# A change to a kernel

A Trainium2 kernel in Tile for eight cores. Each change is traced through the code before it is run; then its result is given, and at the end why.

## The inputs

From the reference program:

~~~python
D_MODEL = 1024
BATCH = 1
SEQ = 256
DEPTH = 2
GRID_W = 64
N_FOURIER_GROUPS = 4
FOURIER_GROUP_DIM = D_MODEL // N_FOURIER_GROUPS
N_HEADS = 16
HEAD_DIM = D_MODEL // N_HEADS
WIN_H_MAX = 8
WIN_W = 16
D_FF_DENSE = 2816
N_EXPERTS = 8
TOP_K = 2
D_FF_EXPERT = 3584
MOE_BLOCK = 256
RMS_EPS = 1e-6
N_EVEN = (DEPTH + 1) // 2
N_ODD = DEPTH // 2
kernel_name = "hybrid_fnet_natten_moe_encoder"
_drawn_inputs = setup_float32
def setup_float32(seed: int = 0) -> dict:
    key = jax.random.key(0)
    ks = jax.random.split(key, 20)
    def w(k, shape, fan_in):
        return jax.random.normal(k, shape, jnp.float32) * (fan_in ** -0.5)
    return {
        "x": jax.random.normal(ks[0], (BATCH, SEQ, D_MODEL), jnp.float32),
        "norm_mix": 1.0 + 0.02 * jax.random.normal(ks[1], (DEPTH, D_MODEL), jnp.float32),
        "norm_ffn": 1.0 + 0.02 * jax.random.normal(ks[2], (DEPTH, D_MODEL), jnp.float32),
        "fourier_w_in": w(ks[3], (N_EVEN, D_MODEL, D_MODEL), D_MODEL),
        "fourier_w_out": w(ks[4], (N_EVEN, D_MODEL, D_MODEL), D_MODEL),
        "nat_w_qkv": w(ks[5], (N_ODD, D_MODEL, 3 * D_MODEL), D_MODEL),
        "nat_rpb": 0.1 * jax.random.normal(ks[6], (N_ODD, N_HEADS, 2 * WIN_H_MAX - 1, 2 * WIN_W - 1), jnp.float32),
        "nat_w_o": w(ks[7], (N_ODD, D_MODEL, D_MODEL), D_MODEL),
        "ffn_w_gate": w(ks[8], (N_EVEN, D_MODEL, D_FF_DENSE), D_MODEL),
        "ffn_w_up": w(ks[9], (N_EVEN, D_MODEL, D_FF_DENSE), D_MODEL),
        "ffn_w_down": w(ks[10], (N_EVEN, D_FF_DENSE, D_MODEL), D_FF_DENSE),
        "router_w": w(ks[11], (N_ODD, D_MODEL, N_EXPERTS), D_MODEL),
        "router_b": 0.01 * jax.random.normal(ks[12], (N_ODD, N_EXPERTS), jnp.float32),
        "expert_w_gate": w(ks[13], (N_ODD, N_EXPERTS, D_MODEL, D_FF_EXPERT), D_MODEL),
        "expert_w_up": w(ks[14], (N_ODD, N_EXPERTS, D_MODEL, D_FF_EXPERT), D_MODEL),
        "expert_w_down": w(ks[15], (N_ODD, N_EXPERTS, D_FF_EXPERT, D_MODEL), D_FF_EXPERT),
        "final_norm": 1.0 + 0.02 * jax.random.normal(ks[16], (D_MODEL,), jnp.float32),
    }
def setup_float32(seed=0):
    import zlib
    import numpy as np
    out = dict(_drawn_inputs(seed))
    spreads = {}
    factors = {'router_b': 4.34, 'final_norm': 2.865}
    for name, (base, spread) in spreads.items():
        noise = np.random.default_rng([zlib.crc32(name.encode()), seed]).standard_normal(out[name].shape)
        drawn = base * np.exp(spread * noise) if base else spread * noise
        out[name] = __import__('jax').numpy.asarray(drawn.astype(out[name].dtype))
    for name, factor in factors.items():
        out[name] = (out[name] * factor).astype(out[name].dtype)
    return out
def setup_inputs():
    return {k: jnp.asarray(v).astype(jnp.bfloat16) for k, v in setup_float32(0).items()}
~~~

## The kernel

This version passes the check below.

~~~python
import ml_dtypes
import numpy as np
from contextlib import ExitStack
import concourse.bass as bass
from concourse import mybir
BF = mybir.dt.bfloat16
F32 = mybir.dt.float32
AF = mybir.ActivationFunctionType
ALU = mybir.AluOpType
AX = mybir.AxisListType
ET = mybir.EngineType
GROUPS = [list(range(8))]
EPS = 1e-6
NEG = -1.0e30
CAP = 96
SUB = 96
REST = 256 - CAP
NFT = 28
ALL = ("core_a", "core_b", "hbm")
def input_shard_spec():
    return {
        "fourier_w_in": (None, None, ALL),
        "fourier_w_out": (None, ("core_a", "core_b"), None),
        "nat_w_o": (None, ALL, None),
        "nat_rpb": (None, ALL, None, None),
        "ffn_w_gate": (None, None, ALL),
        "ffn_w_up": (None, None, ALL),
        "ffn_w_down": (None, ALL, None),
        "expert_w_gate": (None, ALL, None, None),
        "expert_w_up": (None, ALL, None, None),
        "expert_w_down": (None, ALL, None, None),
    }
C_ID, C_SG, C_G, C_U, C_M01, C_NEG, C_IOTA, C_F, C_T, C_Q, C_N = 0, 128, 130, 258, 386, 450, 514, 610, 738, 770, 898
def _consts():
    c = np.zeros((128, C_N), np.float32)
    p = np.arange(128)
    c[:, C_ID:C_ID + 128] = np.eye(128)
    half, t, q2, l = p // 64, (p // 32) % 2, (p // 16) % 2, p % 16
    q = half * 2 + q2
    c[:, C_G:C_G + 128] = (t[:, None] == t[None]) & (l[:, None] == l[None])
    c[:, C_U:C_U + 128] = p[:, None] < p[None]
    c[:, C_SG] = 1.0 - 2.0 * (p % 2)
    col = p % 64
    st = np.clip(col - 8, 0, 48)
    kc = np.arange(64)
    inw = (kc[None] >= st[:, None]) & (kc[None] < st[:, None] + 16)
    c[:, C_M01:C_M01 + 64] = -1.0 * inw
    c[:, C_NEG:C_NEG + 64] = np.where(inw, 0.0, -NEG)
    c[:, C_IOTA:C_IOTA + SUB] = np.arange(SUB)[None]
    c[:, C_F:C_F + 128] = (p[:, None] // 64 == p[None] // 64) & (p[:, None] % 64 == 63 - p[None] % 64)
    c[p, C_T + t * 16 + l] = q == 0
    c[0:4, C_Q:C_Q + 128] = np.arange(4)[:, None] == q[None]
    return c.astype(ml_dtypes.bfloat16)
def _dft():
    k = np.arange(256)
    ang = 2.0 * np.pi * ((k[:, None] * k[None]) % 256) / 256.0
    co, si = np.cos(ang) / 16.0, np.sin(ang) / 16.0
    return np.concatenate([co[:, :128], si[:, :128]], 1).astype(ml_dtypes.bfloat16)
class Kern:
    def __init__(self, tc, ins, outs):
        self.tc, self.nc, self.ins, self.outs = tc, tc.nc, ins, outs
        self.gate = None
        self.half = None
    def dep(self, inst, on):
        self.tc.add_manual_dep(getattr(inst, "ins", inst), getattr(on, "ins", on).name,
                               mybir.DependencyInfo(mybir.DependencyClass.Sync, mybir.DependencyReason.DATA),
                               reason="queue order")
    def load(self, out, in_, eng=None):
        d = (eng or self.nc.sync).dma_start(out=out, in_=in_)
        if self.gate is not None:
            self.dep(d, self.gate)
            self.gate = None
        return d
    def stream(self, n):
        while n > 0 and self.todo:
            kind, i, j = self.todo[0]
            if kind == "d":
                f0, f1 = self.dsp[i][j:j + 2]
                src = self.ins["expert_w_down"][0, 0, f0 * 128:f1 * 128, i * 256:(i + 1) * 256].rearrange("(k p) f -> p k f", p=128)
                nk = f1 - f0
            else:
                src = self.ins["expert_w_gate" if kind == "g" else "expert_w_up"][0, 0, :, i * 256:(i + 1) * 256].rearrange("(k p) f -> p k f", p=128)
                nk = 8
            if self.half is None:
                self.ch[kind, i, j] = self.ring()[:, :nk * 256].rearrange("p (k f) -> p k f", f=256)
                k0 = 0
            else:
                k0 = self.half
            k1 = k0 + nk // 2 if n == 0.5 and k0 == 0 else nk
            self.load(self.ch[kind, i, j][:, k0:k1], src[:, k0:k1])
            self.half = None if k1 == nk else k1
            n -= (k1 - k0) / nk
            if k1 == nk:
                self.todo.pop(0)
    def warm(self, n, ps=None):
        if ps is None:
            ps = self.pp.tile([128, 512], F32, name="ps")
        for _ in range(n):
            self.nc.tensor.matmul(ps[:], self.wsrc[:, :128], self.wsrc[:], start=True, stop=True)
    def rstd(self, ssq_ap, name):
        nc = self.nc
        n = ssq_ap.shape[-1]
        ms = self.sm.tile([128, 2], F32, name="ms" + name)
        r = self.sm.tile([128, 2], F32, name="r" + name)
        nc.vector.tensor_scalar(ms[:, :n], ssq_ap, 1.0 / 1024.0, EPS, ALU.mult, ALU.add)
        if n == 1:
            nc.vector.memset(r[:, 1:2], 1.0)
        self.powi = nc.gpsimd.tensor_tensor(r[:, :n], ms[:, :n], self.mhalf[:, :n], ALU.pow)
        return r
    def a2a_start(self, cc, sem, recv, part, half=None):
        src = part[:] if half is None else part[:, half]
        if half is None:
            src = src.rearrange("s h t f -> s (h t f)")
            dst = recv[:]
            nj = 8
        else:
            src = src.rearrange("s t f -> s (t f)")
            dst = recv[half * 64:(half + 1) * 64, :, :]
            nj = 4
        return cc.remote_dma_broadcast_einops(dst, src, remote_sem=sem,
                                              rearrange="R (S p) (j f) -> S (j p) R f", sizes={"j": nj})
    def residual(self, hsrc, ident):
        ps = [self.pp.tile([128, 512], F32, name="ps") for _ in range(2)]
        for a in range(2):
            self.nc.tensor.matmul(ps[a][:, :128], ident, hsrc[:, a * 128:(a + 1) * 128], start=True, stop=False)
        return ps
    def sum_recv(self, ps, recv):
        for a in range(2):
            for r in range(8):
                self.nc.tensor.matmul(ps[a][:, :128], self.cst[:, C_ID:C_ID + 128], recv[:, r, a * 128:(a + 1) * 128], start=False, stop=r == 7)
        return [ps[a][:, :128] for a in range(2)]
    def sum_recv_t(self, ps, recv):
        for a in range(2):
            for r in range(8):
                self.nc.tensor.matmul(ps[a][:, :128], recv[:, r, a * 128:(a + 1) * 128], self.cst[:, C_ID:C_ID + 128], start=False, stop=r == 7)
        return [ps[a][:, :128] for a in range(2)]
    def reduce_scatter(self, part, nwarm, first=None, mid=None, both=False):
        nc, tc = self.nc, self.tc
        recv = self.xp.tile([128, 2176], BF, name="xch", bufs=3)[:, :2048].rearrange("p (r f) -> p r f", r=8)
        with tc.collective(replica_groups=GROUPS, shared_outs=[recv], sems=1) as cc:
            (sem,) = cc.sems
            inc = self.a2a_start(cc, sem, recv, part, 0)
            inc += self.a2a_start(cc, sem, recv, part, 1)
            cc.wait_inc(sem, inc, acquire=[recv])
        if both:
            tok = [self.pp.tile([128, 512], F32, name="ps") for _ in range(2)]
            ps = self.big[:2]
        else:
            ps = [self.pp.tile([128, 512], F32, name="ps") for _ in range(2)]
        for a in range(2):
            hs = slice(a * 128, (a + 1) * 128)
            if first is not None:
                nc.tensor.matmul(ps[a][:, :128], first[:, hs], self.cst[:, C_ID:C_ID + 128], start=True, stop=False)
            else:
                nc.tensor.matmul(ps[a][:, :128], self.identf[:], self.hT[:, hs], start=True, stop=False)
            if both:
                nc.tensor.matmul(tok[a][:, :128], self.hT[:, hs], self.identf[:], start=True, stop=False)
        if mid is not None:
            mid()
        self.warm(nwarm, self.big[3])
        if both:
            y = self.sum_recv(tok, recv)
            return y, self.sum_recv_t(ps, recv)
        return self.sum_recv_t(ps, recv)
    def scale_sumsq(self, y, g, out, name):
        nc = self.nc
        sq = self.wk.tile([128, 256], BF, name="sq")
        ssq = self.sm.tile([128, 2], F32, name="ssq" + name)
        for a in range(2):
            hs = slice(a * 128, (a + 1) * 128)
            nc.vector.tensor_tensor(out[:, hs], y[a], g[:, hs], ALU.mult)
            nc.scalar.activation(sq[:, hs], y[a], AF.Square, accum_out=ssq[:, a:a + 1])
        return ssq
    def tok_sum(self, ssq):
        ps = self.pp.tile([128, 512], F32, name="ps")
        for a in range(2):
            self.nc.tensor.matmul(ps[:, :1], self.gf[:], ssq[:, a:a + 1], start=a == 0, stop=a == 1)
        return ps[:, :1]
    def keep(self, y):
        for a in range(2):
            self.nc.scalar.copy(self.h[:, a * 128:(a + 1) * 128], y[a])
    def norm_gather(self, y, g, name, nw):
        nc, tc = self.nc, self.tc
        mine = self.xp.tile([128, 256], BF, name="mine", bufs=2)
        sq = self.wk.tile([128, 256], BF, name="sq")
        for a in range(2):
            hs = slice(a * 128, (a + 1) * 128)
            nc.vector.tensor_tensor(mine[:, hs], y[a], g[:, hs], ALU.mult)
            nc.scalar.activation(sq[:, hs], y[a], AF.Square)
        for a in range(2):
            nc.scalar.copy(self.hT[:, a * 128:(a + 1) * 128], y[a])
        sv = sq[:].rearrange("c (a h t q p) -> c a h q t p", a=2, h=2, t=2, q=2)
        pw = self.pp.tile([128, 512], F32, name="ps")
        for i in range(8):
            nc.tensor.matmul(pw[0:1, :32].rearrange("o (t p) -> o t p", t=2), self.onesb[:, 0:1], sv[:, i // 4, (i // 2) % 2, i % 2], start=i == 0, stop=i == 7)
        rr = self.sm.tile([1, 2, 32], F32, name="rr" + name)
        nc.vector.tensor_scalar(rr[:, 0, :], pw[0:1, :32], 1.0 / 1024.0, EPS, ALU.mult, ALU.add)
        self.gate = nc.gpsimd.tensor_tensor(rr[:, 1, :], rr[:, 0, :], self.mhalf[0:1, :], ALU.pow)
        self.warm(3)
        rrow = self.sm.tile([1, 2, 32], BF, name="rrow" + name)
        nc.vector.tensor_copy(rrow[:, 0, :], rr[:, 1, :])
        nc.vector.tensor_tensor(rrow[:, 1, :], rr[:, 1, :], rrow[:, 0, :], ALU.subtract)
        ev = self.xp.tile([128, 2176], BF, name="xch", bufs=3)[:, :2048].rearrange("p (r f) -> p r f", r=8)
        rall = self.xp.tile([1, 8, 2, 32], BF, name="rall" + name)
        with tc.collective(replica_groups=GROUPS, shared_outs=[ev, rall[:]], sems=2, stream="gather") as cc:
            inc = cc.remote_dma_broadcast_einops(ev, mine[:], remote_sem=cc.sems[0], repeat="R p f -> S p R f")
            inc2 = cc.remote_dma_broadcast_einops(rall[:].rearrange("o r c f -> o r (c f)"), rrow[:].rearrange("o c f -> o (c f)"), remote_sem=cc.sems[1], repeat="R p f -> S p R f")
            self.rtrig = cc.last_trigger
            cc.wait_inc(cc.sems[0], inc, acquire=[ev])
            cc.wait_inc(cc.sems[1], inc2, acquire=[rall[:]])
        self.warm(nw)
        e = ev.rearrange("c r (a h t q p) -> c a h q t r p", a=2, h=2, t=2, q=2)
        def hT(k):
            q, a = k // 2, k % 2
            return e[:, a, q // 2, q % 2]
        return hT, rall
    def rbcast(self, rall):
        nc = self.nc
        ps = self.pp.tile([128, 512], F32, name="ps")
        for c in range(2):
            nc.tensor.matmul(ps[:, :256], self.ones1[:], rall[:, :, c, :].rearrange("o r (t p) -> o t r p", t=2), start=c == 0, stop=c == 1)
        rb = self.wk.tile([128, 256], F32, name="rbc")
        nc.scalar.copy(rb[:], ps[:, :256])
        return rb
    def evac(self, i, out, in_):
        if i % 2 == 0:
            return self.nc.vector.tensor_copy(out, in_)
        return self.nc.scalar.copy(out, in_)
    def silu_mul(self, out, g, u, shape):
        nc = self.nc
        th = self.wk.tile(shape, F32, name="th", bufs=2)
        nc.scalar.activation(th[:], g, AF.Tanh, scale=0.5)
        nc.vector.scalar_tensor_tensor(th[:], th[:], 1.0, g, ALU.add, ALU.mult)
        nc.vector.scalar_tensor_tensor(out, th[:], 0.5, u, ALU.mult, ALU.mult)
    def proj_partial(self, lhs, rhs, nk):
        nc = self.nc
        part = self.wk.tile([128, 2, 2, 512], BF, name="part", bufs=2)
        for k in range(nk):
            for n in range(2):
                for t in range(2):
                    nc.tensor.matmul(self.big[2 * n + t][:], lhs(k, t), rhs(k, n), start=k == 0, stop=k == nk - 1)
                    if k == nk - 1:
                        self.gate = self.evac(t, part[:, n, t, :], self.big[2 * n + t][:])
        return part
    def overflow(self, ex, pos, sel, gate, extra):
        nc, ins, cst = self.nc, self.ins, self.cst
        wk, pp = self.wk, self.pp
        subs = [(o, min(SUB, REST - o)) for o in range(0, REST, SUB)]
        assert len(subs) == 2
        ident = cst[:, C_ID:C_ID + 128]
        posb = self.sm.tile([128, 2, 2], F32, name="posb")
        sg = wk.tile([128, 2, 2, REST], BF, name="pr")
        for j, (o, n) in enumerate(subs):
            nc.vector.tensor_scalar(posb[:, j, :], pos[:], float(-CAP - o), None, ALU.add)
            for t in range(2):
                for g, w in enumerate((sel, gate)):
                    nc.vector.tensor_scalar(sg[:, g, t, o:o + n], cst[:, C_IOTA:C_IOTA + n], posb[:, j, t:t + 1], w[:, t:t + 1], ALU.is_equal, ALU.mult)
        xs = wk.tile([128, 8, REST], BF, name="w4k")
        for k in range(8):
            ps = self.big[k % 4]
            for t in range(2):
                nc.tensor.matmul(ps[:, :REST], ex[:, t, k // 4, (k // 2) % 2, (k % 2) * 128:(k % 2) * 128 + 128], sg[:, 0, t, :],
                                 start=t == 0, stop=t == 1)
            self.evac(k, xs[:, k, :], ps[:, :REST])
        GT = wk.tile([128, 2, 256], BF, name="pT")
        for j, (o, n) in enumerate(subs):
            ps = self.big[j]
            for t in range(2):
                nc.tensor.matmul(ps[:n, t * 128:(t + 1) * 128], sg[:, 1, t, o:o + n], ident, start=True, stop=True)
            nc.vector.tensor_copy(GT[:n, j, :], ps[:n, :256])
        z = wk.tile([128, 512], BF, name="u")
        nc.vector.memset(z[:], 0.0)
        acc = [(self.big[2 * j + c], j, c, o, n) for j, (o, n) in enumerate(subs) for c in range(2)]
        for p, j, c, o, n in acc:
            nc.tensor.matmul(p[:n, :], z[:, :n], z[:], start=True, stop=False)
        w = self.xp.tile([128, 2176], BF, name="xch", bufs=3)[:, :2048].rearrange("p (j k f) -> p j k f", j=2, k=8)
        wd = wk.tile([128, 1024], BF, name="w4kb")
        a = wk.tile([128, REST], BF, name="act")
        gu = pp.tile([128, 2, REST], F32, name="ps")
        with self.tc.For_i(0, NFT) as f:
            for j, nm in enumerate(("expert_w_gate", "expert_w_up")):
                nc.sync.dma_start(out=w[:, j], in_=ins[nm][0, 0, :, bass.ds(f * 128, 128)].rearrange("(k p) f -> p k f", p=128))
            nc.sync.dma_start(out=wd[:], in_=ins["expert_w_down"][0, 0, bass.ds(f * 128, 128), :])
            for j in range(2):
                for k in range(8):
                    nc.tensor.matmul(gu[:, j, :], w[:, j, k, :], xs[:, k, :], start=k == 0, stop=k == 7)
            self.silu_mul(a[:], gu[:, 0], gu[:, 1], [128, REST])
            for p, j, c, o, n in acc:
                nc.tensor.matmul(p[:n, :], a[:, o:o + n], wd[:, c * 512:(c + 1) * 512], start=False, stop=False)
        for p, j, c, o, n in acc:
            nc.tensor.matmul(p[:n, :], z[:, :n], z[:], start=False, stop=True)
        ys = self.xp.tile([128, 2176], BF, name="xch", bufs=3)[:, :2048].rearrange("p (j c f) -> p j c f", j=2, c=2)
        for j, (o, n) in enumerate(subs):
            for c in range(2):
                self.evac(c, ys[:n, j, c, :], self.big[2 * j + c][:n, :])
        for c in range(2):
            for t in range(2):
                ps = self.big[2 * c + t]
                for j, (o, n) in enumerate(subs):
                    nc.tensor.matmul(ps[:], GT[:n, j, t * 128:(t + 1) * 128], ys[:n, j, c, :], start=j == 0, stop=j == 1)
                self.evac(t, extra[:, c, t, :], ps[:])
    def run(self):
        with ExitStack() as st:
            tc = self.tc
            st.enter_context(tc.manual_schedule(engines={ET.PE, ET.SP}))
            self.cp = st.enter_context(tc.sbuf_pool(name="cp", bufs=1))
            self.sm = st.enter_context(tc.sbuf_pool(name="sm", bufs=1))
            self.wk = st.enter_context(tc.sbuf_pool(name="wk", bufs=1))
            self.xp = st.enter_context(tc.sbuf_pool(name="xp", bufs=1))
            self.rg = st.enter_context(tc.sbuf_pool(name="rg", bufs=1))
            self.pp = st.enter_context(tc.tile_pool(name="pp", bufs=4, space=bass.MemoryType.PSUM))
            self.pa = st.enter_context(tc.tile_pool(name="pa", bufs=1, space=bass.MemoryType.PSUM))
            self.body()
    def ring(self):
        return self.rg.tile([128, 2048], BF, name="ring", bufs=self.RB)
    def body(self):
        tc, nc, ins, outs = self.tc, self.nc, self.ins, self.outs
        cp, sm, wk, xp, rg, pp, pa = self.cp, self.sm, self.wk, self.xp, self.rg, self.pp, self.pa
        self.RB = 31
        self.ch = {}
        self.dsp = [[0, 7, 14, 21, 28]] * 3 + [[0, 7, 14, 21, 25, 28]]
        self.todo = [(k, i, 0) for i in range(14) for k in "gu"] + [("d", i, j) for i in range(4) for j in range(len(self.dsp[i]) - 1)]
        x = ins["x"]
        c_dram = nc.inline_tensor(_consts(), "c_tab")
        cs_dram = nc.inline_tensor(_dft(), "cs_tab")
        r8 = np.arange(8)
        oh_np = np.concatenate([np.eye(8), (r8 % 2 == 0)[:, None], (r8 % 2 == 1)[:, None], np.zeros((8, 6))], 1)
        oh_dram = nc.inline_tensor(oh_np.astype(np.float32), "oh_tab")
        xt = self.ring()[:].rearrange("p (t f) -> p t f", t=2)
        self.cst = cst = cp.tile([128, C_N], BF, name="cst")
        gm0 = cp.tile([128, 8], BF, name="gm0")
        sc = nc.gpsimd
        self.load(xt[:, 0, :], x[0, 0:128, :])
        self.load(cst[:, :C_G], c_dram[:, :C_G])
        self.load(xt[:, 1, :], x[0, 128:256, :])
        self.load(gm0[:], ins["norm_mix"][0, :].rearrange("(p k) -> p k", p=128))
        rt = self.ring()
        win = rt[:, :1024].rearrange("p (k c) -> p k c", k=8)
        cs = rt[:, 1024:].rearrange("p (h t c) -> p h t c", h=2, t=2)
        self.load(win, ins["fourier_w_in"][0].rearrange("(p k) c -> p k c", p=128))
        self.load(cs[:, 0], cs_dram[:, :].rearrange("(t p) f -> p t f", p=128))
        wout = self.ring()[:].rearrange("p (k f) -> p k f", k=2)
        self.load(wout, ins["fourier_w_out"][0].rearrange("(k p) f -> p k f", p=128))
        pid = nc.sync.partition_id()
        oh = cp.tile([128, 16], F32, name="oh")
        self.load(oh[:], oh_dram[bass.ds(pid, 1), :].broadcast_to([128, 16]))
        self.load(cst[:, C_G:], c_dram[:, C_G:])
        hb = cp.tile([128, 256], BF, name="hb")
        rt3 = self.ring()
        graw = rt3[:4, :1024].rearrange("p (a f) -> p a f", a=4)
        rawr = cp.tile([128, 2, 256], BF, name="rawr")
        rten = ins["nat_rpb"][0].tensor
        wr = rt3[:8, 1024:]
        rb = cp.tile([128, 8], BF, name="rb")
        small = []
        for hq in range(2):
            for t in range(2):
                b0 = hq * 64 + t * 32
                small.append((hb[b0:b0 + 32, :], x[0, bass.ds(pid * 16 + t * 128, 16), hq * 512:(hq + 1) * 512].rearrange("p (q f) -> q p f", q=2)))
        for r2 in range(2):
            small.append((rawr[r2 * 64:(r2 + 1) * 64, :, :], bass.AP(rten, (5 - r2) * 31 - 48, [[1, 64], [465, 2], [1, 256]])))
        self.load(graw[:, 0:3:2, :], ins["norm_ffn"].rearrange("n (q f) -> q n f", q=4), sc)
        self.load(graw[:, 1, :], ins["norm_mix"][1].rearrange("(q f) -> q f", q=4), sc)
        self.load(graw[:, 3, :], ins["final_norm"].rearrange("(q f) -> q f", q=4), sc)
        self.load(wr, ins["router_w"][0].rearrange("(k c) e -> k (c e)", c=128), sc)
        self.load(rb[:], ins["router_b"][0:1, :].broadcast_to([128, 8]), sc)
        gsrc = ins["ffn_w_gate"][0].rearrange("(k p) f -> p k f", p=128)
        usrc = ins["ffn_w_up"][0].rearrange("(k p) f -> p k f", p=128)
        dsrc = ins["ffn_w_down"][0]
        t0, t1, t2, t3, t4 = [self.ring() for _ in range(5)]
        gk, uk = [None] * 8, [None] * 8
        for tl, o, src, k0, k1, dst in ((t0, 0, gsrc, 0, 5, gk), (t1, 0, gsrc, 5, 8, gk), (t1, 1056, usrc, 0, 2, uk),
                                        (t2, 0, usrc, 2, 7, uk), (t3, 0, usrc, 7, 8, uk)):
            v = tl[:, o:o + (k1 - k0) * 352].rearrange("p (k f) -> p k f", f=352)
            self.load(v, src[:, k0:k1, :])
            for k in range(k0, k1):
                dst[k] = v[:, k - k0, :]
            for _ in range(2):
                if small:
                    self.load(*small.pop(0))
        self.stream(0.5)
        wd = [t4[:, :1024], t4[:, 1024:], t3[:96, 352:1376]]
        def load_down():
            self.load(t4[:].rearrange("p (k f) -> p k f", k=2), dsrc[0:256, :].rearrange("(k p) f -> p k f", p=128))
            self.load(wd[2], dsrc[256:352, :])
        self.onesb = onesb = cp.tile([128, 128], BF, name="onesb")
        nc.gpsimd.memset(onesb[:], 1.0)
        self.wsrc = cp.tile([128, 512], BF, name="wsrc")
        nc.vector.memset(self.wsrc[:], 0.0)
        self.mhalf = cp.tile([128, 32], F32, name="mhalf")
        nc.vector.memset(self.mhalf[:], -0.5)
        self.ones1 = cp.tile([1, 128], BF, name="ones1")
        nc.vector.memset(self.ones1[:], 1.0)
        ident = cst[:, C_ID:C_ID + 128]
        self.big = big = [pa.tile([128, 512], F32, name=f"big{i}") for i in range(4)]
        gm0f = cp.tile([128, 8], F32, name="gm0f")
        nc.vector.tensor_copy(gm0f[:], gm0[:])
        ssx = sm.tile([128, 2], F32, name="ssx")
        xT = wk.tile([128, 8, 256], BF, name="w4k")
        sqx = wk.tile([128, 1024], BF, name="w4kb")
        for t in range(2):
            nc.scalar.activation(sqx[:], xt[:, t, :], AF.Square, accum_out=ssx[:, t:t + 1])
        r0 = self.rstd(ssx[:], "0")
        self.warm(9)
        for k in range(8):
            ps = pp.tile([128, 2, 128], BF, name="ps")
            for t in range(2):
                nc.tensor.transpose(ps[:, t, :], xt[:, t, :].rearrange("s (p k) -> s k p", k=8)[:, k, :], ident)
            pv = ps[:].rearrange("p a b -> p (a b)")
            if k not in (4, 7):
                nc.vector.tensor_scalar(xT[:, k, :], pv, gm0f[:, k:k + 1], None, ALU.mult)
            else:
                nc.scalar.activation(xT[:, k, :], pv, AF.Copy, scale=gm0f[:, k:k + 1])
        sgf = cp.tile([128, 1], F32, name="sgf")
        nc.vector.tensor_copy(sgf[:], cst[:, C_SG:C_SG + 1])
        nc.vector.tensor_scalar(cs[:, 1], cs[:, 0], sgf[:], None, ALU.mult)
        dtab = cp.tile([128, 2, 256], BF, name="dtab")
        nc.vector.tensor_scalar(dtab[:], cs[:, :, 0, :], oh[:, 8:9], None, ALU.mult)
        nc.vector.scalar_tensor_tensor(dtab[:], cs[:, :, 1, :], oh[:, 9:10], dtab[:], ALU.mult, ALU.add)
        u = wk.tile([128, 512], BF, name="u")[:, :256].rearrange("p (t f) -> p t f", t=2)
        for t in range(2):
            ps = pp.tile([128, 512], F32, name="ps")
            for k in range(8):
                nc.tensor.matmul(ps[:, :128], xT[:, k, t * 128:(t + 1) * 128], win[:, k, :], start=k == 0, stop=k == 7)
            nc.vector.tensor_scalar(u[:, t, :], ps[:, :128], r0[:, t:t + 1], None, ALU.mult)
        self.warm(2)
        ps = pp.tile([128, 512], F32, name="ps")
        for hf_ in range(2):
            for t in range(2):
                nc.tensor.matmul(ps[:, hf_ * 256:(hf_ + 1) * 256], u[:, t, :], cs[:, hf_, t, :], start=t == 0, stop=t == 1)
        pq = wk.tile([128, 2, 2, 128], BF, name="pq")
        pv = ps[:].rearrange("p (h c x) -> p c h x", h=2, c=2)
        nc.vector.tensor_copy(pq[:, 0], pv[:, 0])
        nc.scalar.activation(pq[:, 1], pv[:, 1], AF.Copy, scale=-1.0)
        self.warm(2)
        fT = wk.tile([128, 2, 256], BF, name="fT")
        for l in range(2):
            ps = pp.tile([128, 512], F32, name="ps")
            for j in range(2):
                nc.tensor.matmul(ps[:, :256], dtab[:, l, j * 128:(j + 1) * 128],
                                 pq[:, j].rearrange("p h x -> p (h x)"), start=j == 0, stop=j == 1)
            self.evac(l, fT[:, l, :], ps[:, :256])
        self.warm(2)
        part = self.proj_partial(lambda k, t: fT[:, k, t * 128:(t + 1) * 128],
                                 lambda k, n: wout[:, k, n * 512:(n + 1) * 512], 2)
        self.h = h = cp.tile([128, 256], F32, name="h")
        self.stream(2)
        self.gf = gf = cp.tile([128, 128], F32, name="gf")
        nc.gpsimd.tensor_copy(gf[:], cst[:, C_G:C_G + 128])
        self.identf = identf = cp.tile([128, 128], F32, name="identf")
        nc.gpsimd.tensor_copy(identf[:], ident)
        self.tsel = cp.tile([128, 32], F32, name="tsel")
        nc.gpsimd.tensor_copy(self.tsel[:], cst[:, C_T:C_T + 32])
        self.hT = cp.tile([128, 256], F32, name="hT")
        gbt = cp.tile([128, 2, 256], BF, name="gbt")
        gtt = cp.tile([128, 3, 256], BF, name="gtt")
        gb = [None, None, gbt[:, 0, :], gbt[:, 1, :]]
        gT = [gtt[:, i, :] for i in range(3)]
        wrf = cp.tile([128, 8, 8], F32, name="wrf")
        raw = cp.tile([128, 2, 219], BF, name="raw")
        def setup():
            for i in range(3):
                gps = pp.tile([128, 512], F32, name="ps")
                for a in range(2):
                    nc.tensor.matmul(gps[:, a * 128:(a + 1) * 128], graw[:, i, a * 128:(a + 1) * 128], cst[0:4, C_Q:C_Q + 128], start=True, stop=True)
                nc.scalar.copy(gT[i], gps[:, :256])
            psr = pp.tile([128, 512], F32, name="ps")
            nc.tensor.matmul(psr[:, :438].rearrange("p (a b) -> p a b", a=2), cst[:, C_F:C_F + 128], rawr[:, :, :219], start=True, stop=True)
            nc.scalar.copy(raw[:].rearrange("p a b -> p (a b)"), psr[:, :438])
        def setup2():
            gps = pp.tile([128, 512], F32, name="ps")
            nc.tensor.matmul(gps[:], cst[0:4, C_Q:C_Q + 128], graw[:, 2:4, :].rearrange("q a f -> q (a f)"), start=True, stop=True)
            nc.scalar.copy(gbt[:], gps[:].rearrange("p (a f) -> p a f", a=2))
            psw = pp.tile([128, 8, 8], BF, name="ps")
            for e in range(8):
                nc.tensor.transpose(psw[:, e, :], wr.rearrange("k (c e) -> k e c", e=8)[:, e, :], cst[:8, C_ID:C_ID + 8])
            nc.scalar.copy(wrf[:], psw[:].rearrange("p e k -> p k e"))
        y = self.reduce_scatter(part, 5, hb[:], setup)
        wq2, wvo = self.ring(), self.ring()
        wq = [wq2[:, :1024].rearrange("p (k f) -> p k f", k=8), wq2[:, 1024:].rearrange("p (k f) -> p k f", k=8),
              wvo[:, :1024].rearrange("p (k f) -> p k f", k=8)]
        qsrc = ins["nat_w_qkv"][0]
        def ldq(j):
            self.load(wq[j], qsrc[:, bass.ds(pid * 128 + j * 1024, 128)].rearrange("(k p) f -> p k f", p=128))
        hT, rall = self.norm_gather(y, gT[0], "1", 7)
        bias = cp.tile([128, 2, 2, 256], BF, name="bias")
        for hd in range(2):
            for t in range(2):
                bv = bias[:, hd, t, :].rearrange("p (a k) -> p a k", a=4)
                rv = bass.AP(raw[:].tensor, raw[:, hd, :].offset + (2 - 2 * t) * 31, [raw[:].ap[0], [31, 4], [1, 64]])
                bi = nc.gpsimd.tensor_tensor(bv, rv, cst[:, C_M01:C_M01 + 64].unsqueeze(1).broadcast_to([128, 4, 64]), ALU.mult)
                self.dep(bi, self.rtrig)
                nc.gpsimd.tensor_tensor(bv, bv, cst[:, C_NEG:C_NEG + 64].unsqueeze(1).broadcast_to([128, 4, 64]), ALU.add)
        load_down()
        ldq(0)
        ldq(1)
        ldq(2)
        wo = wvo[:, 1024:]
        self.load(wo, ins["nat_w_o"][0])
        self.stream(2.5)
        act = wk.tile([128, 3, 256], BF, name="act")
        for f in range(3):
            m = 128 if f < 2 else 96
            pg = pp.tile([128, 512], F32, name="ps")
            pu = pp.tile([128, 512], F32, name="ps")
            for j, (pst, w) in enumerate(((pg, gk), (pu, uk))):
                for k in range(8):
                    nc.tensor.matmul(pst[:m, :256], w[k][:, f * 128:f * 128 + m], hT(k), start=k == 0, stop=k == 7)
                if f == 0 and j == 0:
                    rbc = self.rbcast(rall)
            gn = wk.tile([128, 256], F32, name="gn", bufs=2)
            th = wk.tile([128, 256], F32, name="th", bufs=2)
            un = wk.tile([128, 256], F32, name="un", bufs=2)
            nc.vector.tensor_tensor(gn[:m], pg[:m, :256], rbc[:m], ALU.mult)
            nc.scalar.activation(th[:m], gn[:m], AF.Tanh, scale=0.5)
            nc.vector.tensor_tensor(un[:m], pu[:m, :256], rbc[:m], ALU.mult)
            nc.vector.scalar_tensor_tensor(gn[:m], th[:m], 1.0, gn[:m], ALU.add, ALU.mult)
            nc.vector.scalar_tensor_tensor(act[:m, f, :], gn[:m], 0.5, un[:m], ALU.mult, ALU.mult)
        part = self.proj_partial(lambda k, t: act[:128 if k < 2 else 96, k, t * 128:(t + 1) * 128],
                                 lambda k, n: wd[k][:, n * 512:(n + 1) * 512], 3)
        self.stream(2.5)
        y = self.reduce_scatter(part, 9, mid=setup2)
        hT, rall = self.norm_gather(y, gT[1], "2", 7)
        self.stream(7)
        qk = []
        for j in range(2):
            ps = pp.tile([128, 512], F32, name="ps")
            for k in range(8):
                nc.tensor.matmul(ps[:, :256], wq[j][:, k, :], hT(k), start=k == 0, stop=k == 7)
            o = wk.tile([128, 256], BF, name=f"qk{j}")
            if j == 0:
                rbc = self.rbcast(rall)
            nc.vector.scalar_tensor_tensor(o[:], ps[:, :256], -0.125 if j == 0 else 1.0, rbc[:], ALU.mult, ALU.mult)
            qk.append(o)
        v = wk.tile([128, 2, 128], BF, name="v")
        psv = pp.tile([128, 512], F32, name="ps")
        def vproj(k0):
            for k in range(k0, k0 + 4):
                nc.tensor.matmul(psv[:, :256], wq[2][:, k, :], hT(k), start=k == 0, stop=k == 7)
        vT = wk.tile([128, 256], BF, name="vT")
        vproj(0)
        s = wk.tile([128, 2, 2, 256], F32, name="w4kb")
        nmax = sm.tile([128, 2, 2], F32, name="nmax")
        ssum = sm.tile([128, 2, 2], F32, name="ssum")
        pr = wk.tile([128, 2, 2, 256], BF, name="pr")
        for hd in range(2):
            ps = pp.tile([128, 2, 256], F32, name="ps")
            if hd == 1:
                vproj(4)
                nc.vector.tensor_tensor(vT[:], psv[:, :256], rbc[:], ALU.mult)
            for t in range(2):
                nc.tensor.matmul(ps[:, t, :], qk[0][hd * 64:(hd + 1) * 64, t * 128:(t + 1) * 128],
                                 qk[1][hd * 64:(hd + 1) * 64, :], start=True, stop=True)
            for t in range(2):
                nc.vector.tensor_tensor_reduce(out=s[:, hd, t, :], in0=bias[:, hd, t, :], in1=ps[:, t, :], scale=1.0, scalar=-NEG,
                                               op0=ALU.add, op1=ALU.min, accum_out=nmax[:, hd, t:t + 1])
            for t in range(2):
                nc.scalar.activation(pr[:, hd, t, :], s[:, hd, t, :], AF.Exp, scale=-1.0, bias=nmax[:, hd, t:t + 1],
                                     accum_out=ssum[:, hd, t:t + 1])
        psv = pp.tile([128, 2, 128], BF, name="ps")
        for t in range(2):
            nc.tensor.transpose(psv[:, t, :], vT[:, t * 128:(t + 1) * 128], ident)
        self.warm(3)
        aT = wk.tile([128, 256], BF, name="aT")
        pT = wk.tile([128, 2, 2, 256], BF, name="pT")
        pst = []
        for hd in range(2):
            nc.vector.reciprocal(ssum[:, hd, :], ssum[:, hd, :])
            for t in range(2):
                nc.vector.tensor_scalar(pr[:, hd, t, :], pr[:, hd, t, :], ssum[:, hd, t:t + 1], None, ALU.mult)
            ps = pp.tile([128, 2, 256], BF, name="ps")
            for kt in range(2):
                for t in range(2):
                    nc.tensor.transpose(ps[:, kt, t * 128:(t + 1) * 128], pr[:, hd, t, kt * 128:(kt + 1) * 128], ident)
            pst.append(ps)
            if hd == 0:
                nc.vector.tensor_copy(v[:], psv[:])
            self.evac(1 - hd, pT[:, hd], ps[:])
        po = [None, None]
        for hd in range(2):
            po[hd] = pp.tile([128, 512], F32, name="ps")
            for kt in range(2):
                nc.tensor.matmul(po[hd][hd * 64:(hd + 1) * 64, :256], v[:, kt, hd * 64:(hd + 1) * 64], pT[:, hd, kt, :], start=kt == 0, stop=kt == 1)
            self.evac(1 - hd, aT[hd * 64:(hd + 1) * 64, :], po[hd][hd * 64:(hd + 1) * 64, :256])
        self.warm(2)
        part = self.proj_partial(lambda k, t: aT[:, t * 128:(t + 1) * 128],
                                 lambda k, n: wo[:, n * 512:(n + 1) * 512], 1)
        self.stream(3.5)
        y, yt = self.reduce_scatter(part, 12, both=True)
        hf = wk.tile([128, 256], F32, name="hf")
        ssq = self.scale_sumsq(y, gb[2], hf, "3")
        hfT = wk.tile([128, 2, 128], F32, name="hfT")
        for a in range(2):
            nc.vector.tensor_tensor(hfT[:, a], yt[a], gT[2][:, a * 128:(a + 1) * 128], ALU.mult)
        r = self.rstd(self.tok_sum(ssq), "3")
        ps = pp.tile([128, 512], F32, name="ps")
        for a in range(2):
            for q in range(4):
                w0 = (q // 2) * 64 + (q % 2) * 16
                nc.tensor.matmul(ps[:48, :8], hfT[:, a, w0:w0 + 48], wrf[:, 2 * q + a, :], start=a == 0 and q == 0, stop=a == 1 and q == 3)
        pay = xp.tile([128, 256], BF, name="pay")
        nc.scalar.activation(pay[:], hf[:], AF.Copy, scale=r[:, 0:1])
        self.keep(y)
        lg = sm.tile([64, 8], F32, name="lg")
        plg = xp.tile([64, 16], BF, name="plg")
        nc.gpsimd.memset(plg[:], 0.0)
        nc.vector.scalar_tensor_tensor(lg[:48], ps[:48, :8], r[:48, 0:1], rb[:48], ALU.mult, ALU.add)
        nc.vector.tensor_copy(plg[:48, 0:8], lg[:48])
        self.gate = nc.vector.tensor_tensor(plg[:48, 8:16], lg[:48], plg[:48, 0:8], ALU.subtract)
        evt = xp.tile([128, 2176], BF, name="xch", bufs=3)
        ev = evt[:, :2048].rearrange("p (j f) -> p j f", j=8)
        lall = xp.tile([128, 4, 16], BF, name="lall")
        with tc.collective(replica_groups=GROUPS, shared_outs=[ev, lall[:]], sems=2, stream="gather") as cc:
            inc2 = cc.remote_dma_broadcast_einops(lall[:], plg[:], remote_sem=cc.sems[1], repeat="R (j p) f -> S (R p) j f", sizes={"j": 4})
            inc = cc.remote_dma_broadcast_einops(ev, pay[:], remote_sem=cc.sems[0], repeat="R (j p) f -> S (R p) j f", sizes={"j": 8})
            cc.wait_inc(cc.sems[1], inc2, acquire=[lall[:]])
            cc.wait_inc(cc.sems[0], inc, acquire=[ev])
        self.stream(len(self.todo) - 4 - (0.5 if self.half else 0))
        self.warm(12)
        ex = ev.rearrange("p (h t q) f -> p t h q f", h=2, t=2)
        L = sm.tile([128, 2, 8], F32, name="L")
        nc.vector.tensor_tensor(L[:], lall[:, 0:4:2, 0:8], lall[:, 0:4:2, 8:16], ALU.add)
        m8 = sm.tile([128, 2, 8], F32, name="m8")
        lo8 = sm.tile([128, 2, 8], F32, name="lo8")
        lo = sm.tile([128, 2], F32, name="lo")
        sel = sm.tile([128, 2], F32, name="sel")
        selb = sm.tile([128, 2], BF, name="selb")
        for t in range(2):
            nc.vector.max(m8[:, t, :], L[:, t, :])
        nc.vector.tensor_tensor(lo8[:], L[:], oh[:, 0:8].unsqueeze(1).broadcast_to([128, 2, 8]), ALU.mult)
        nc.vector.tensor_reduce(lo[:], lo8[:], AX.X, ALU.add)
        nc.vector.tensor_tensor(selb[:], lo[:], m8[:, :, 1], ALU.is_ge)
        ps = pp.tile([128, 512], F32, name="ps")
        nc.tensor.matmul(ps[:, 0:1], cst[:, C_U:C_U + 128], selb[:, 0:1], start=True, stop=True)
        nc.tensor.matmul(ps[:, 1:2], cst[:, C_U:C_U + 128], selb[:, 1:2], start=True, stop=False)
        nc.tensor.matmul(ps[:, 1:2], onesb[:], selb[:, 0:1], start=False, stop=True)
        for t in range(2):
            nc.tensor.matmul(ps[:, 2:3], onesb[:], selb[:, t:t + 1], start=t == 0, stop=t == 1)
        nc.vector.tensor_tensor(sel[:], lo[:], m8[:, :, 1], ALU.is_ge)
        pos = sm.tile([128, 2], F32, name="pos")
        nc.scalar.copy(pos[:], ps[:, :2])
        posp = ps
        cnt = sm.tile([1, 1], mybir.dt.int32, name="cnt")
        nc.vector.tensor_copy(cnt[:], ps[0:1, 2:3])
        S = wk.tile([128, 2, CAP], BF, name="S")
        for t in range(2):
            nc.vector.tensor_scalar(S[:, t, :], cst[:, C_IOTA:C_IOTA + CAP], posp[:, t:t + 1], sel[:, t:t + 1], ALU.is_equal, ALU.mult)
        xs = wk.tile([128, 8, CAP], BF, name="xs")
        for kk in range(2):
            ps = pp.tile([128, 4, CAP], F32, name="ps")
            for k4 in range(4):
                k = kk * 4 + k4
                for t in range(2):
                    nc.tensor.matmul(ps[:, k4, :], ex[:, t, k // 4, (k // 2) % 2, (k % 2) * 128:(k % 2) * 128 + 128], S[:, t, :],
                                     start=t == 0, stop=t == 1)
            for j in range(2):
                ev_ = self.evac(j, xs[:, kk * 4 + 2 * j:kk * 4 + 2 * j + 2, :], ps[:, 2 * j:2 * j + 2, :])
                if j == 0:
                    xs_done = ev_
        d = sm.tile([128, 2, 2], F32, name="d")
        for i, a in enumerate((lo[:], m8[:, :, 1])):
            self.dep(nc.vector.tensor_tensor(d[:, i, :], a, m8[:, :, 0], ALU.subtract), xs_done)
        nc.scalar.activation(d[:], d[:], AF.Exp)
        nc.vector.tensor_scalar(d[:, 1, :], d[:, 1, :], 1.0, None, ALU.add)
        nc.vector.reciprocal(d[:, 1, :], d[:, 1, :])
        gate = sm.tile([128, 2], F32, name="gate")
        nc.vector.tensor_tensor(gate[:], d[:, 0, :], d[:, 1, :], ALU.mult)
        nc.vector.tensor_tensor(gate[:], gate[:], sel[:], ALU.mult)
        GS = wk.tile([128, 2, CAP], BF, name="GS")
        for t in range(2):
            nc.vector.tensor_scalar(GS[:, t, :], cst[:, C_IOTA:C_IOTA + CAP], pos[:, t:t + 1], gate[:, t:t + 1], ALU.is_equal, ALU.mult)
        extra = wk.tile([128, 2, 2, 512], BF, name="part", bufs=2)
        nc.gpsimd.memset(extra[:], 0.0)
        ncnt = nc.values_load(cnt[0:1, 0:1], engines=[ET.PE, ET.Activation, ET.DVE, ET.Pool, ET.SP], min_val=0, max_val=256)
        aall = wk.tile([128, NFT, CAP], BF, name="aall")
        GT = wk.tile([128, 256], BF, name="GT")
        for i in range(14):
            pgu = pp.tile([128, 2, 2, CAP], F32, name="ps")
            for j, kk in ((0, "g"), (1, "u")):
                for f in range(2):
                    for k in range(8):
                        nc.tensor.matmul(pgu[:, j, f, :], self.ch[kk, i, 0][:, k, f * 128:(f + 1) * 128], xs[:, k, :], start=k == 0, stop=k == 7)
            self.silu_mul(aall[:, 2 * i:2 * i + 2, :], pgu[:, 0], pgu[:, 1], [128, 2, CAP])
            if i == 1:
                ps = pp.tile([128, 2, 128], BF, name="ps")
                for t in range(2):
                    nc.tensor.transpose(ps[:CAP, t, :], GS[:, t, :], ident)
                nc.vector.tensor_copy(GT[:CAP, :], ps[:CAP].rearrange("p a b -> p (a b)"))
            if i == 4:
                with tc.If(ncnt > CAP):
                    self.overflow(ex, pos, sel, gate, extra)
                self.stream(4)
        part = wk.tile([128, 2, 2, 512], BF, name="part", bufs=2)
        yT = wk.tile([128, 4, 2, CAP], BF, name="yT")
        ys = wk.tile([128, 4, 256], BF, name="ys")
        recv = xp.tile([128, 2176], BF, name="xch", bufs=3)[:, :2048].rearrange("p (r f) -> p r f", r=8)
        def down(cb):
            pss = [pp.tile([128, 512], F32, name="ps") for _ in range(2)]
            for j in range(4):
                for c in range(2):
                    for f in range(7):
                        nc.tensor.matmul(pss[c][:, :CAP], self.ch["d", cb, j][:, f, c * 128:(c + 1) * 128], aall[:, j * 7 + f, :],
                                         start=j == 0 and f == 0, stop=j == 3 and f == 6)
            if cb == 0:
                for c in range(3):
                    prime(c)
            for c in range(2):
                self.evac(c, yT[:, cb, c, :], pss[c][:, :CAP])
        def down_rows(cb, after):
            ps = pp.tile([128, 512], F32, name="ps")
            d = self.dsp[cb]
            for j in range(len(d) - 1):
                for f in range(d[j], d[j + 1]):
                    nc.tensor.matmul(ps[:CAP, :256], aall[:, f, :], self.ch["d", cb, j][:, f - d[j], :], start=f == 0, stop=f == NFT - 1)
                if after:
                    after.pop(0)()
            nc.vector.tensor_copy(ys[:CAP, cb, :], ps[:CAP, :256])
        def flip(cb):
            ps = pp.tile([128, 2, 128], BF, name="ps")
            for c in range(2):
                nc.tensor.transpose(ps[:CAP, c, :], yT[:, cb, c, :], ident)
            self.evac(cb, ys[:CAP, cb, :], ps[:CAP].rearrange("p a b -> p (a b)"))
        def acc(cb, t):
            return big[cb if t == 0 or cb < 3 else 1][:, t * 256:(t + 1) * 256]
        def prime(cb):
            for t in range(2):
                nc.tensor.matmul(acc(cb, t), ident, extra[:, cb // 2, t, (cb % 2) * 256:(cb % 2) * 256 + 256], start=t == 0 or cb == 3, stop=False)
        def comb(cb):
            for t in range(2):
                nc.tensor.matmul(acc(cb, t), GT[:CAP, t * 128:(t + 1) * 128], ys[:CAP, cb, :], start=False, stop=t == 1 or cb == 3)
            for t in range(2):
                self.evac(t, part[:, cb // 2, t, (cb % 2) * 256:(cb % 2) * 256 + 256], acc(cb, t))
        sems = [None, None]
        with tc.collective(replica_groups=GROUPS, shared_outs=[recv], sems=2) as cc:
            incs = []
            down(0)
            flip(0)
            down(1)
            comb(0)
            flip(1)
            down(2)
            comb(1)
            incs.append(self.a2a_start(cc, cc.sems[0], recv, part, 0))
            down_rows(3, [lambda: flip(2), lambda: comb(2), lambda: prime(3)])
            self.warm(1, big[0])
            comb(3)
            self.warm(2, big[0])
            incs.append(self.a2a_start(cc, cc.sems[1], recv, part, 1))
            for hq in range(2):
                cc.wait_inc(cc.sems[hq], incs[hq], acquire=[recv[hq * 64:(hq + 1) * 64]])
        ps = self.residual(h[:], identf[:])
        self.warm(5)
        y = self.sum_recv(ps, recv)
        on = xp.tile([128, 256], BF, name="on")
        ssq = self.scale_sumsq(y, gb[3], on, "4")
        r = self.rstd(self.tok_sum(ssq), "4")
        ov = xp.tile([128, 2176], BF, name="xch", bufs=3)[:, :2048].rearrange("p (r f) -> p r f", r=8)
        rt = xp.tile([128, 8, 2], F32, name="rt")
        with tc.collective(replica_groups=GROUPS, shared_outs=[ov, rt[:]], sems=3, stream="gather") as cc:
            incs = [cc.remote_dma_broadcast_einops(ov[:, 4 * hq:4 * hq + 4, :], on[hq * 64:(hq + 1) * 64, :], remote_sem=cc.sems[hq],
                                                   repeat="R (j p) f -> S (R p) j f", sizes={"j": 4}) for hq in range(2)]
            inc2 = cc.remote_dma_broadcast_einops(rt[:], r[:], remote_sem=cc.sems[2], repeat="R (j p) f -> S (R p) j f", sizes={"j": 8})
            cc.wait_inc(cc.sems[0], incs[0], acquire=[ov[:, 0:4, :]])
            cc.wait_inc(cc.sems[2], inc2, acquire=[rt[:]])
            cc.wait_inc(cc.sems[1], incs[1], acquire=[ov[:, 4:8, :]])
        oview = ov.rearrange("p (h t q) f -> p h t (q f)", h=2, t=2)
        os_ = wk.tile([128, 2, 2, 512], BF, name="w4kb")
        for hq in range(2):
            for t in range(2):
                if t == 0 or hq == 1:
                    nc.vector.tensor_scalar(os_[:, hq, t, :], oview[:, hq, t], rt[:, 2 * t, 0:1], None, ALU.mult)
                else:
                    nc.scalar.activation(os_[:, hq, t, :], oview[:, hq, t], AF.Copy, scale=rt[:, 2 * t, 0:1])
                (nc.sync if t == 0 else nc.scalar).dma_start(out=outs[0][0, t * 128:(t + 1) * 128, hq * 512:(hq + 1) * 512], in_=os_[:, hq, t])
def kernel(tc, ins, outs):
    Kern(tc, ins, outs).run()
~~~

## The check

Each version is built for the chip and then run in the instruction-level simulator with its race detector on. The run must end, and the outputs must be finite and agree with the reference within bounds. A version can fail by a data race, a semaphore race, a deadlock, NaN or inf, wrong values, a read of memory that it has not written, or a refusal by the build. The simulator fills memory that was never written with NaN and refuses most reads of bytes that still belong to an earlier tile. Tile gives a tile its slot at its first write; tiles of one tag take their slots in the order in which the code first writes them, while other ready work may be reordered; a deadlock over slots is found when the kernel is built.

## Change 1, to the kernel above

~~~diff
--- before.py
+++ after.py
@@ -192,14 +192,17 @@
         sv = sq[:].rearrange("c (a h t q p) -> c a h q t p", a=2, h=2, t=2, q=2)
         pw = self.pp.tile([128, 512], F32, name="ps")
         for i in range(8):
-            nc.tensor.matmul(pw[0:1, :32].rearrange("o (t p) -> o t p", t=2), self.onesb[:, 0:1], sv[:, i // 4, (i // 2) % 2, i % 2], start=i == 0, stop=i == 7)
-        rr = self.sm.tile([1, 2, 32], F32, name="rr" + name)
-        nc.vector.tensor_scalar(rr[:, 0, :], pw[0:1, :32], 1.0 / 1024.0, EPS, ALU.mult, ALU.add)
-        self.gate = nc.gpsimd.tensor_tensor(rr[:, 1, :], rr[:, 0, :], self.mhalf[0:1, :], ALU.pow)
+            nc.tensor.matmul(pw[:32, :1], sv[:, i // 4, (i // 2) % 2, i % 2], self.onesb[:, 0:1], start=i == 0, stop=i == 7)
+        rr = self.sm.tile([32, 2], F32, name="rr" + name)
+        nc.vector.tensor_scalar(rr[:, 0:1], pw[:32, :1], 1.0 / 1024.0, EPS, ALU.mult, ALU.add)
+        nc.gpsimd.tensor_tensor(rr[:, 1:2], rr[:, 0:1], self.mhalf[:32, :1], ALU.pow)
         self.warm(3)
+        pr = self.pp.tile([128, 512], F32, name="ps")
+        gate = nc.tensor.matmul(pr[0:1, :32], rr[:, 1:2], self.identf[:32, :32], start=True, stop=True)
         rrow = self.sm.tile([1, 2, 32], BF, name="rrow" + name)
-        nc.vector.tensor_copy(rrow[:, 0, :], rr[:, 1, :])
-        nc.vector.tensor_tensor(rrow[:, 1, :], rr[:, 1, :], rrow[:, 0, :], ALU.subtract)
+        nc.vector.tensor_copy(rrow[:, 0, :], pr[0:1, :32])
+        nc.vector.tensor_tensor(rrow[:, 1, :], pr[0:1, :32], rrow[:, 0, :], ALU.subtract)
+        self.gate = gate
         ev = self.xp.tile([128, 2176], BF, name="xch", bufs=3)[:, :2048].rearrange("p (r f) -> p r f", r=8)
         rall = self.xp.tile([1, 8, 2, 32], BF, name="rall" + name)
         with tc.collective(replica_groups=GROUPS, shared_outs=[ev, rall[:]], sems=2, stream="gather") as cc:
~~~

### Trace

1. The diff touches one function, `norm_gather`, called twice (names "1" and "2").
 - Reduction loop: operands swap. Stationary is now `sv[:, i // 4, (i // 2) % 2, i % 2]`, moving `self.onesb[:, 0:1]`, output `pw[:32, :1]` instead of `pw[0:1, :32]`.
 - `rr` goes from `[1, 2, 32]` to `[32, 2]` F32; the mean and the pow work on columns over 32 partitions, with `self.mhalf[:32, :1]`.
 - New PSUM tile `pr`, tag "ps" of pool `pp`, and a new fp32 matmul `rr[:, 1:2]` against `self.identf[:32, :32]`.
 - `rrow` copy and residual read `pr[0:1, :32]` in place of `rr[:, 1, :]`.
 - `self.gate` becomes that matmul instead of the GpSimd pow.

2. Reduction arithmetic. `sq` is `[128, 256]`, split as `(a h t q p)` with strides 128, 64, 32, 16, 1. For i=0 the slice covers columns 0..15 and 32..47; i=3 (a=0, h=1, q=1) covers 80..95 and 112..127; i=7 covers 208..223 and 240..255. Each slice is `[128, 2, 16]`, 32 stationary columns in order t*16+p. `lhsT.T @ rhs` gives `[32, 1]`, entry t*16+p holding the sum over 128 channels. Eight slices accumulate with start at i=0 and stop at i=7. This is the transpose of the old row, with the same 32-entry order.

3. Is a stationary operand with two free dimensions accepted for a 2-D output? Dim 0 is still the partition dim, stepping one row, and the two later dims are steps inside the partition; the Trainium skill's SBUF page says an operand is a start address with step/count pairs for later dims. On size checking, `nc.tensor.matmul(pst[:m, :256], w[k]..., hT(k)...)` pairs a multi-dimensional moving operand with a flat output, so totals rather than shapes decide there. No printed line uses such a stationary operand, so a small doubt over the builder stays. Column count 32 and output partitions 32 agree; both inputs are bf16 and contract over 128 partitions.

4. PSUM state of `pw`. Output occupies one fp32 column in quadrant 0 of its bank. The first matmul carries start, which clears the bits of that bank and quadrant; the other seven accumulate in the same column. `warm(3)` takes its own tile, hence another bank. Nothing else opens a group in `pw`.

5. Mean and pow. DVE reads `pw[:32, :1]` (one PSUM input) and writes `rr[:, 0:1]` on partitions 0..31. GpSimd reads `rr[:, 0:1]` and `mhalf[:32, :1]`, both SBUF, and writes `rr[:, 1:2]`. `mhalf` is `[128, 32]` and is wholly set by `nc.vector.memset(self.mhalf[:], -0.5)`, so the 32 new partitions read there are written. The mean is positive after EPS, so the pow is finite.

6. New matmul legality. `lhsT = rr[:, 1:2]` is `[32, 1]`, `rhs = identf[:32, :32]` is `[32, 32]`: K=32, M=1, N=32, output `pr[0:1, :32]`. Both are F32, both start at partition 0. The result is sum over k of rr[k,1]*I[k,j] = rr[j,1], a transpose. Is `identf` written in time? `nc.gpsimd.tensor_copy(identf[:], ident)` comes in `body` before the first `reduce_scatter`, which itself reads `self.identf`/`cst` before `norm_gather`. With name "1" `reduce_scatter` passes `hb` and uses cst, but the copy is still earlier in program text and Tile tracks the read-after-write. That closes it.

7. Who reads `pr`? `tensor_copy` reads PSUM into bf16 `rrow[:, 0, :]`; `tensor_tensor` reads `pr` as its first input and SBUF `rrow[:, 0, :]` as its second. One PSUM tensor input each, legal under the Trainium skill's PSUM page, which limits a VectorE instruction to one. Both start at partition 0. The low word remains value minus its bf16 rounding, so `rall` and `rbcast` receive the same hi/lo pair in the same `(t p)` order.

8. Slots of tag "ps", four. Could the additional tile deadlock the in-order PE? At call 1 the two result tiles y0, y1 hold two slots; `setup` cycles gps x3 and psr through the other two, each freed by an ACT copy. Then pw, the warm tile and pr are first written. With y0=s0, y1=s1, pw=s2 and warm=s3, pr is a fifth tile and needs any release: the warm tile after its three matmuls, pw after the DVE mean, or y0 after its mult, Square and `hT` copy. All of those precede and none depends on `pr`. At call 2, `setup2` frees through ACT copies likewise. In both calls `warm(nw)` next needs a slot, and pr itself is freed by the two DVE reads, which depend on nothing later on PE. No cycle.

9. Cross-engine chain: PE `pw` → DVE mean → Pool pow → PE `pr` → DVE `rrow` → collective send. Does PE's waiting for Pool meet Pool waiting for PE? The Pool bias ops depend on `self.rtrig`, which is taken after both sends; the pow precedes the second send, that of `rrow`, by data dependence. At call 2 there are no bias ops. The receive waits come after. Pool needs only earlier PE work, so the chain runs forward.

10. The gate. `self.gate = gate` feeds `self.dep(d, self.gate)`, which uses `getattr(on, "ins", on).name`; earlier gates are `evac` results and pow results, and here a matmul result. Its return form is not printed. The next consumers are `load_down()` at call 1 and `self.stream(7)` at call 2, both SP loads after the gate. Does PE before `pr` need one of these loads? Its operands there are `sq`, `onesb`, `wsrc`, `rr` and `identf`; none comes from those loads. The SP wait is therefore satisfiable. Gates left over from `proj_partial` are consumed by `stream(2)` and `stream(2.5)` before this assignment.

11. Space: `rr` drops from 256 to 8 bytes per partition and `pr` is a rotating bank within the four already owned. Nothing grows. Unordered access: `rr` columns are written by DVE and Pool and read by PE, all tracked tiles, with the manual `dep` only adding order.

12. Weighing. The values and entry order match the former ones; the fp32 pass through the identity is the form `reduce_scatter` also uses with `hT` at call 2. The riskiest new access is the PE read of `rr[:, 1:2]` into a fifth "ps" tile, closed by the tracked pow dependence and by releases that do not depend on `pr`. The residual doubt is the builder's view of the two-dimensional stationary slice and of a matmul as the gate. A pass is expected.

Verdict before the run: it passes the check (chance of passing: 86 in 100).

### Result

The version was refused by the build.

~~~text
AssertionError: matmul: the stationary operand (lhsT) lowers to [[256, 128], [32, 2], [1, 16]], which must be a [K, M] pattern with exactly one free dimension (got 3 dims including the partition dim); slice or rearrange lhsT so its free dims merge (the compiler back end: "RHS AP can only have one free dimension")
~~~

## Trying a fix

Step 3 left this open. The message's [[256, 128], [32, 2], [1, 16]] is `sv[:, i // 4, (i // 2) % 2, i % 2]`: 128 partitions of the 256-column `sq`, t stepping 32, p stepping 1. The swap made it stationary; one 32-column run must replace it, so `sq` needs q outside t.

~~~diff
--- before.py
+++ after.py
@@ -187,11 +187,10 @@
             hs = slice(a * 128, (a + 1) * 128)
             nc.vector.tensor_tensor(mine[:, hs], y[a], g[:, hs], ALU.mult)
-            nc.scalar.activation(sq[:, hs], y[a], AF.Square)
+            nc.scalar.activation(sq[:, hs].rearrange("c (q m p) -> c q m p", q=2, p=16), y[a].rearrange("c (m q p) -> c q m p", q=2, p=16), AF.Square)
         for a in range(2):
             nc.scalar.copy(self.hT[:, a * 128:(a + 1) * 128], y[a])
-        sv = sq[:].rearrange("c (a h t q p) -> c a h q t p", a=2, h=2, t=2, q=2)
         pw = self.pp.tile([128, 512], F32, name="ps")
         for i in range(8):
-            nc.tensor.matmul(pw[:32, :1], sv[:, i // 4, (i // 2) % 2, i % 2], self.onesb[:, 0:1], start=i == 0, stop=i == 7)
+            nc.tensor.matmul(pw[:32, :1], sq[:, i * 32:(i + 1) * 32], self.onesb[:, 0:1], start=i == 0, stop=i == 7)
         rr = self.sm.tile([32, 2], F32, name="rr" + name)
         nc.vector.tensor_scalar(rr[:, 0:1], pw[:32, :1], 1.0 / 1024.0, EPS, ALU.mult, ALU.add)
~~~

Each half of `sq` is now stored as q, then m = (h, t), then p, so every run of 32 columns is one (a, q, h) with t*16+p inside, and eight runs cover all 256 columns once. The stationary operand has one free dimension. The Square reads PSUM with three free dimensions (2, 4, 16), a new form. No tile grows. The matmul as gate, first reached now, is the other doubt; both look small. Chance of passing: 86 in 100.

The patched version passed the check.

The run confirms the repacked `sq`, the three-free-dimension Square and the matmul as gate together; the patched version was not run on a chip. The patch cures the fault and keeps the whole change; only the order of the eight partial sums differs. "one 32-column run must replace it" is too strong: fixing t as well leaves 16 adjacent columns, also one free dimension. No other printed stationary slice needs mending.

## Why change 1 failed

The rule that decides comes from the message: a stationary operand must be `[K, M]` with exactly one free dimension (DoubleRow modes apart). It binds the stationary side alone. Before the change the gapped slice was the moving operand, and `self.onesb[:, 0:1]`, a single column, was stationary, so the rule was met.

On a chip. The build refuses this version, so no program exists and nothing reaches a chip.

The trace in hindsight. Step 3 went wrong. It asked the right question, then leaned on "totals rather than shapes decide there", citing `hT(k)`, a moving operand, and a general statement about operand patterns from the SBUF page. It assumed that the stationary side accepts what the moving side accepts.

The printed code gave warning. Multi-dimensional slices such as `hT(k)` and the old `sv[...]` are moving, while stationary operands such as `w[k][:, f * 128:f * 128 + m]`, `xT[:, k, t * 128:(t + 1) * 128]` and `ex[..., (k % 2) * 128:(k % 2) * 128 + 128]` each keep one free dim. Step 2 had computed columns 0..15 and 32..47, so the gap was on the page. Step 3 noted that no printed line uses such a stationary operand, yet step 12 kept it as a residual doubt.

Step 12's remark that `reduce_scatter` uses the same fp32 form at call 2 is only loosely right: there `self.identf[:]` is stationary and `self.hT[:, hs]` moving. The order used for `pr`, with the data stationary and `identf` moving, is printed in the `both` branch, `nc.tensor.matmul(tok[a][:, :128], self.hT[:, hs], self.identf[:], start=True, stop=False)`.

Step 12's other doubt, the matmul as the gate, is settled: the patched version keeps `self.gate = gate` and passes.

To carry over. When a change swaps the two operands of a plain matmul (no DoubleRow), write out the step and count of each free dim of the new stationary slice and check that they merge into one; a slice whose free dims do not merge may be accepted as the moving operand, but it is refused there. A slice with one constant step between its columns is still one free dim.
